# A change to a kernel

A Trainium2 kernel in raw Bass. Each change is traced through the code before it is run; then its result is given, and at the end why.

## The inputs

From the reference program:

~~~python
D_MODEL = 1024
BATCH = 1
SEQ = 512
DEPTH = 1
F32 = jnp.float32
EPS = 1e-6
MEM_LEN = 256
GRID_W = 64
CONV_W = 3
ML_HEADS = 4
ML_HEAD_DIM = 128
ML_WIDTH = ML_HEADS * ML_HEAD_DIM
ML_CHUNK = 64
NA_HEADS = 8
NA_HEAD_DIM = 64
NA_WIDTH = NA_HEADS * NA_HEAD_DIM
NA_WIN_ROWS_MAX = 8
NA_WIN_COLS = 16
XA_HEADS = 4
XA_HEAD_DIM = 128
XA_WIDTH = XA_HEADS * XA_HEAD_DIM
N_BRANCHES = 3
D_FF = 2816
IN_SPLITS = (ML_WIDTH, ML_WIDTH, ML_WIDTH, ML_WIDTH, 4 * ML_HEADS, 3 * NA_WIDTH, XA_WIDTH, N_BRANCHES * D_MODEL)
IN_WIDTH = sum(IN_SPLITS)
NEG_INIT = -1e30
DEPTH_2 = 2
N_A = DEPTH_2 // 2
N_B = DEPTH_2 - N_A
N_HEADS = 16
HEAD_DIM = D_MODEL // N_HEADS
Q_BLOCK = 128
_drawn_inputs = setup_inputs
def setup_inputs(seed=0):
    out = dict(first_inputs(seed))
    for name, value in second_inputs(seed + 1).items():
        if name != "x":
            out[name + "_2"] = value
    return out
def setup_inputs(seed=0):
    import zlib
    import numpy as np
    out = dict(_drawn_inputs(seed))
    spreads = {}
    factors = {'b_ml_igate': 8.0,
     'b_ml_conv': 7.156,
     'ml_norm_g': 2.826,
     'na_rpb': 5.397,
     'mem_norm_g': 8.0,
     'b_merge_gate': 8.0,
     'b_ffn_conv': 4.186,
     'attn_norm_2': 3.394,
     'ffn_norm_2': 5.395,
     'kv_norm_2': 28.728,
     'k_norm_2': 32.707,
     'q_norm_2': 27.253}
    for name, (base, spread) in spreads.items():
        noise = np.random.default_rng([zlib.crc32(name.encode()), seed]).standard_normal(out[name].shape)
        drawn = base * np.exp(spread * noise) if base else spread * noise
        out[name] = __import__('jax').numpy.asarray(drawn.astype(out[name].dtype))
    for name, factor in factors.items():
        out[name] = (out[name] * factor).astype(out[name].dtype)
    return out
~~~

## The kernel

This version passes the check below. Parts that the changes do not touch are left out, as marked.

~~~python
import numpy as np
import concourse.bass as bass
from concourse import mybir
F32 = mybir.dt.float32
F32R = mybir.dt.float32r
ALU = mybir.AluOpType
ACT = mybir.ActivationFunctionType
AX = mybir.AxisListType
P = 128
D = 1024
KB = D // P
S = 512
TB = S // P
M = 256
MB = M // P
F = 2816
FB = F // P
NSLOT = 4
UW = KB * P
EPS = 1e-6
NEG = -1e30
ML_H, XA_H, FA_PAIRS, NA_PAIRS = 4, 4, 8, 4
GRID = 64
RPB_R, RPB_C = 15, 31
RPB_W = GRID - 16 + RPB_C + GRID - 16
DOWN_KC = (8, 7, 7)
_COLS = [("mix_g", KB), ("mem_g", KB), ("mlc0", 8), ("mlc1", 8), ("mlc2", 8), ("mlb", 8), ("mlg", 4),
# ... lines 28 to 31 left out
COL, NCOL = {}, 0
# ... lines 33 to 35 left out
SLOTS = []
# ... lines 37 to 54 left out
UNITS = [u for u, _ in SLOTS if u is not None]
UIDX = {u: n for n, u in enumerate(UNITS)}
NATT = len(UNITS)
BIAS_AFTER = {("naq", 0): 0, ("naq", 1): 1, ("naq", 3): 2, ("mlq", 0): 3}
STEPS = [s for _, s in SLOTS if s is not None and s[0] in ("xa", "na")]
SIDX = {s: n for n, s in enumerate(STEPS)}
LEV = {}
VEV = {}
PRE, EXTRA = [], []
GATE_T = SLOTS.index((("gate", 0), ("xa", 0, 3)))
# ... lines 65 to 68 left out
    if _prev is not None and _prev[0] in ("memv", "nav", "mlv"):
# ... lines 70 to 80 left out
U, O = {}, {}
# ... lines 82 to 86 left out
UM, OM = U["merge"] - 6, O["merge"] - 6
FA_L = 7
# ... lines 89 to 92 left out
NUNITS = _u
HALF = ("mlq", "mlk", "mlo", "mg")
SPL = {"mem": 0, "x": 8, "out": 16, "down0": 24, "aout": 32, "down1": 40, "bout": 48}
NORM = {"mem": 0, "x": 1, "out": 2, "down0": 3, "aout": 4, "down1": 5, "bout": 6}
def two_blocks(nc, A, out):
    base = (nc.sbuf_base + 63) // 64 * 64
    top = [base]
    def fixed(name, shape, dt=F32):
        t = nc.alloc_sbuf_tensor_at(name, shape, dt, offset=top[0])
        n = 4
        for d in shape[1:]:
            n *= d
        top[0] += (n + 31) // 32 * 32
        return t
    X = fixed("X", [P, KB, S])
    XH = fixed("XH", [P, KB, S], F32R)
    XL = fixed("XL", [P, KB, S], F32R)
    RAW = fixed("RAW", [P, NSLOT, UW])
    WH = fixed("WH", [P, NSLOT, UW], F32R)
    WL = fixed("WL", [P, NSLOT, UW], F32R)
    R = fixed("R", [P, S])
    RM = fixed("RM", [P, M])
    SS = fixed("SS", [P, S])
    SQ = fixed("SQ", [P, S])
    TA = fixed("TA", [P, S])
    TC = fixed("TC", [P, S])
    TD = fixed("TD", [P, S])
    TE = fixed("TE", [P, S])
    ONES = fixed("ONES", [P, P])
    BLK = fixed("BLK", [P, P])
    IDN = fixed("IDN", [P, P])
    LO = fixed("LO", [P, P])
    UP = fixed("UP", [P, P])
    PAR = fixed("PAR", [P, NCOL])
    HB = fixed("HB", [P, 24])
    UT = fixed("UT", [P, TB, 64])
    EPSC = fixed("EPSC", [P, 2])
    GE = fixed("GE", [P, KB])
    MX = fixed("MX", [P, 2])
    NX = fixed("NX", [P, 2])
    RS = fixed("RS", [P, 2])
    RI = fixed("RI", [P, 2])
    zone = top[0]
    assert zone + 91 * 1024 <= nc.sbuf_usable_end, (zone, nc.sbuf_usable_end)
    def at(name, kib, shape, dt=F32):
        n = 4
        for d in shape[1:]:
            n *= d
        assert kib * 1024 + n <= 91 * 1024
        return nc.alloc_sbuf_tensor_at(name, shape, dt, offset=zone + int(kib * 1024))
    NM = at("NM", 90, [P, 2, P])
    Y = at("Y", 0, [P, 12, S])
    MEMT = at("MEMT", 0, [P, KB, M])
    SX = at("SX", 24, [P, 2, S])
    PT = at("PT", 28, [P, 2, S])
    PB = at("PB", 32, [P, 3, S])
    ZERO = at("ZERO", 32, [P, M])
    GU = at("GU", 34, [64, 2, S])
    Q = at("Q", 38, [P, 2, S])
    K = at("K", 42, [P, 2, S])
    V = at("V", 46, [P, 2, TB, P])
    SO = at("SO", 50, [P, 2, S])
    XQ = at("XQ", 38, [P, 4, S])
    MK = at("MK", 46, [P, 4, M])
    MV = at("MV", 50, [P, MB, 4 * P])
    GT = at("GT", 54, [64, 4, S])
    UE = at("UE", 54, [P, ML_H, 4, S])
    MH = at("MH", 62, [P, KB, M], F32R)
    ML = at("ML", 70, [P, KB, M], F32R)
    QN = at("QN", 62, [P, 2, S])
    KN = at("KN", 66, [P, 2, S])
    VN = at("VN", 70, [P, 2, TB, P])
    BN = at("BN", 74, [P, 2, 2, 14, GRID])
    FI = at("FI", 54, [P, 2, S])
    EG = at("EG", 76, [P, 6, S])
    YH = at("YH", 24, [P, 12, S], F32R)
    YL = at("YL", 48, [P, 12, S], F32R)
    GH = at("GH", 0, [P, KB, S], F32R)
    GL = at("GL", 72, [P, KB, S], F32R)
    FH = at("FH", 0, [P, FB, S], F32R)
    FL = at("FL", 44, [P, FB, S], F32R)
    AH = at("AH", 0, [P, KB, S], F32R)
    AL = at("AL", 16, [P, KB, S], F32R)
    FQ = at("FQ", 32, [P, 2, S])
    FK = at("FK", 36, [P, 2, S])
    FV = at("FV", 40, [P, 2, TB, P])
    FG = at("FG", 44, [P, 2, S])
    FX = at("FX", 48, [P, 2, S])
    FP = at("FP", 52, [P, 2, S])
    CB = at("CB", 56, [P, 2, 2, S])
    FY = at("FY", 64, [P, KB, S])
    FC = at("FC", 80, [16, 3, S])
    NMR = at("NMR", 86, [P, 2, P], F32R)
    IDR = at("IDR", 87, [P, P], F32R)
    UE_AT = (0, 3, 2, 1)
    bank = [nc.alloc_psum_tensor(f"bank{b}", [P, S], F32) for b in range(8)]
    LB = bank[0:2]
    SB = bank[2:4]
    TRB = bank[4:6]
    OB = bank[6:8]
    NB = bank[7]
    gates_d = nc.dram_tensor("gates_scratch", [2, 64, S], F32, kind="Internal").ap()
    fc_d = nc.dram_tensor("forget_scratch", [16, S], F32, kind="Internal").ap()
    sem = nc.alloc_semaphore
    raw_full = [sem(f"raw_full{s}") for s in range(NSLOT)]
    hi_ready, lo_ready, unit_done = sem("hi_ready"), sem("lo_ready"), sem("unit_done")
    lin_free = sem("lin_free")
    par_ready = sem("par_ready")
    x_in, par_in, mem_in, consts, masks = [sem(f"x_in{h}") for h in range(4)], sem("par_in"), sem("mem_in"), sem("consts"), sem("masks")
    sq_ready, split_ready = sem("sq_ready"), sem("split_ready")
    fin_sum = sem("fin_sum")
    norm_sum, r_ready = sem("norm_sum"), sem("r_ready")
    epi_done, half_act, v_src, v_ready = sem("epi_done"), sem("half_act"), sem("v_src"), sem("v_ready")
    extra_full = sem("extra_full")
    s_full, s_read, mx_ready, p_exp, p_ready = (sem(n) for n in ("s_full", "s_read", "mx_ready", "p_exp", "p_ready"))
    t_full, t_out, pv_done, o_free = sem("t_full"), sem("t_out"), sem("pv_done"), sem("o_free")
    bias_in = [sem("bias_in0"), sem("bias_in1")]
    bias_ready = sem("bias_ready")
    gate_dve, gate_act, gates_out, ue_in = sem("gate_dve"), sem("gate_act"), sem("gates_out"), sem("ue_in")
    e_arg, e_ready, ms_full, ms_read, mp_ready, mpv_done, nd_free = (
        sem(n) for n in ("e_arg", "e_ready", "ms_full", "ms_read", "mp_ready", "mpv_done", "nd_free"))
    h_ready, h_sq, h_sum, h_rs, y_arg, y_done = (sem(n) for n in ("h_ready", "h_sq", "h_sum", "h_rs", "y_arg", "y_done"))
    yh_ready, y_ready = sem("yh_ready"), sem("y_ready")
    mg_arg, mg_act, mrg, mrg_hi, mrg_lo = (sem(n) for n in ("mg_arg", "mg_act", "mrg", "mrg_hi", "mrg_lo"))
    conv_ready, glu_ready, ff_ready, ffh_ready, ffl_ready = (
        sem(n) for n in ("conv_ready", "glu_ready", "ff_ready", "ffh_ready", "ffl_ready"))
    a_ready, ah_ready, al_ready = sem("a_ready"), sem("ah_ready"), sem("al_ready")
    fgate_dve, fgate_act, fc_out = sem("fgate_dve"), sem("fgate_act"), sem("fc_out")
    cb_in = [sem("cb_in0"), sem("cb_in1")]
    q_raw, q_sq, q_sum, q_rs, fg_ready = (sem(n) for n in ("q_raw", "q_sq", "q_sum", "q_rs", "fg_ready"))
    f_src, f_trs, f_v, f_g, f_th, f_epi = (sem(n) for n in ("f_src", "f_trs", "f_v", "f_g", "f_th", "f_epi"))
    fs_full, fs_read, fmx, fp_exp, fp_ready, ft_full, ft_out, fpv, fo_free, fy = (
        sem(n) for n in ("fs_full", "fs_read", "fmx", "fp_exp", "fp_ready", "ft_full", "ft_out", "fpv", "fo_free",
                         "fy"))
    oh_ready, ol_ready = sem("oh_ready"), sem("ol_ready")
    out_done = sem("out_done")
    def col(name, n=0, rows=slice(0, P)):
        return PAR[rows, bass.ds(COL[name] + n, 1)]
    def blk(t, n):
        return t[:, bass.ds(n, 1), :].rearrange("p o s -> p (o s)")
    block = nc.Block()
    block.__enter__()
    @block.sync
    def _(sp):
        def load(u0, j, i, per, src, width):
            s = (u0 + j) % NSLOT
            if u0 + j >= NSLOT:
                sp.wait_ge(lo_ready, i * per + (u0 + j - NSLOT + 1))
            sp.dma_start(RAW[:, s, 0:width], src).then_inc(raw_full[s], 16)
        def stream(name, w, iters, per):
            with sp.Fori(0, iters) as i:
                for j in range(per):
                    load(U[name], j, i, per, w[bass.ds(i * per + j, 1), :, :].rearrange("o p n -> p (o n)"), UW)
        def stream_down(name, w):
            with sp.Fori(0, 2) as i:
                for j in range(12):
                    k0 = sum(DOWN_KC[:j % 3]) * P
                    kw = DOWN_KC[j % 3] * P
                    load(U[name], j, i, 12,
                         w[bass.ds(i * 4 + j // 3, 1), :, k0:k0 + kw].rearrange("o p n -> p (o n)"), kw)
        sp.dma_start(PAR[:], A["par"]).then_inc(par_in, 16)
        sp.dma_start(MEMT[:], A["mem"]).then_inc(mem_in, 16)
        for u in range(NATT):
            load(0, u, 0, 0, A["w_att"][u, :, :], UW)
            if u < 4:
                sp.dma_start(X[:, 2 * u:2 * u + 2, :], A["x"][:, 2 * u:2 * u + 2, :]).then_inc(x_in[u], 16)
            if UNITS[u] in BIAS_AFTER:
                p = BIAS_AFTER[UNITS[u]]
                if p == 0:
                    sp.wait_ge(unit_done, 8)
                if p >= 2:
                    sp.wait_ge(s_read, 2 * (SIDX[("na", p - 2, 3)] + 1))
                sp.dma_start(BN[:, p % 2, :, :, :], A["rpb"][p, :, :, :, :]).then_inc(bias_in[p % 2], 16)
            heads = {("mlq", 1): (0,), ("mlq", 2): (1, 2, 3)}.get(UNITS[u], ())
            if heads:
# ... lines 268 to 295 left out
        for p in range(FA_PAIRS + 1):
            for j in range(4):
                if p < FA_PAIRS:
                    load(U["fa"], 4 * p + j, 0, 0, A["w_fa"][4 * p + j, :, :], UW)
                if p >= 1 and j == 1:
                    pp = p - 1
# ... lines 302 to 311 left out
        for n in range(KB):
            sp.wait_ge(lin_free, O["down2"] + n + 3)
            sp.dma_start(out[n, :, :], X[:, n, :]).then_inc(out_done, 16)
        sp.wait_ge(out_done, 16 * KB)
    @block.gpsimd
    def _(pool):
        def lo(u0, j, i, per):
            s = (u0 + j) % NSLOT
            pool.wait_ge(hi_ready, i * per + (u0 + j + 1))
            nc.gpsimd.tensor_tensor(WL[:, s, :], RAW[:, s, :], WH[:, s, :].bitcast(F32), ALU.subtract)\
                .then_inc(lo_ready, 1)
        def los(name, iters, per):
            with pool.Fori(0, iters) as i:
                for j in range(per):
                    lo(U[name], j, i, per)
        for t, v in ((ONES, 1.0), (BLK, 0.0), (IDN, 0.0), (LO, 1.0), (UP, 1.0), (NM, 0.0), (EPSC, EPS), (ZERO, 0.0)):
            nc.gpsimd.memset(t[:], v).then_inc(consts, 1)
        pool.wait_ge(consts, 8)
# ... lines 330 to 382 left out
    def _(act):
        A_ = nc.scalar.activation
        def hi(u0, j, i, per):
            if not isinstance(i, int) or u0 + j + i * per < NUNITS:
                s = (u0 + j) % NSLOT
                act.wait_ge(raw_full[s], i * (16 * per // NSLOT) + 16 * ((u0 + j) // NSLOT + 1))
                if u0 + j >= NSLOT:
                    act.wait_ge(unit_done, i * per + (u0 + j - NSLOT + 1))
                A_(WH[:, s, :], RAW[:, s, :], ACT.Copy).then_inc(hi_ready, 1)
        AHEAD = 3
        LN_EXP = "natural_log_exp_and_others"
        def split(src, n, name, g, dst, width=S):
            c = SPL[name] + n
            if c >= 2:
                act.wait_ge(split_ready, c - 1)
            A_((SQ, TE)[c % 2][:, 0:width], src, ACT.Square)
            A_(dst, src, ACT.Identity, scale=g).then_inc(sq_ready, 1)
        def rstd(name, dst, width, inv):
            if name != "down0":
                act.preload_act_table_set(LN_EXP)
            act.wait_ge(norm_sum, NORM[name] + 1)
            A_(TE[:, 0:width], NB[:, 0:width], ACT.Ln, scale=inv, bias=EPSC[:, 0:1])
            act.drain()
            A_(dst, TE[:, 0:width], ACT.Exp, scale=-0.5).then_inc(r_ready, 1)
        act.preload_act_table_set(LN_EXP)
        act.wait_ge(par_in, 16)
# ... lines 409 to 411 left out
        def x_split(n):
            if n % 2 == 0:
                act.wait_ge(x_in[n // 2], 16)
            split(X[:, n, :], n, "x", col("mix_g", n), XH[:, n, :])
# ... lines 416 to 422 left out
        for t, (un, st) in enumerate(SLOTS):
# ... lines 424 to 442 left out
            if st and st[0] == "ml":
# ... lines 444 to 446 left out
                A_(SX[:, 0, P * s:S], SX[:, 0, P * s:S], ACT.Exp, scale=-1.0)
                A_(SX[:, 1, 0:P * (s + 1)], SX[:, 1, 0:P * (s + 1)], ACT.Exp, scale=-1.0).then_inc(e_ready, 1)
            if st and st[0] in ("ml", "end") and st[1] >= 1:
                h = st[1] - 1
# ... lines 451 to 453 left out
                if st[2] == 3:
# ... lines 455 to 457 left out
                    act.drain()
                    A_(TD[:], TD[:], ACT.Exp, scale=-0.5).then_inc(h_rs, 1)
            if un and un[0] in HALF:
                k = sum(1 for x in UNITS[:u] if x[0] in HALF)
                act.wait_ge(half_act, k + 1)
                if un[0] == "mlo":
                    A_(SO[:, un[1] % 2, :], TA[:], ACT.Tanh, scale=0.5).then_inc(y_arg, 1)
                elif un[0] == "mg":
                    q = un[1]
                    A_(EG[:, q, :], TA[:], ACT.Tanh, scale=0.5, bias=HB[:, q % 3 * 8 + q // 3:q % 3 * 8 + q // 3 + 1])\
                        .then_inc(y_arg, 1)
                else:
                    A_(TA[:], TC[:], ACT.Tanh, scale=0.5).then_inc(y_arg, 1)
            if t == GATE_T + 1:
                act.wait_ge(gate_dve, 1)
# ... lines 473 to 475 left out
                act.drain()
                A_(GT[:, 2, :], GT[:, 2, :], ACT.Ln, bias=ONES[0:64, 0:1]).then_inc(gate_act, 1)
            if t == GATE_T + 4:
                act.wait_ge(gate_dve, 2)
                A_(GU[:, 1, :], GU[:, 1, :], ACT.Exp, scale=-1.0).then_inc(gate_act, 1)
                act.wait_ge(gate_act, 2)
                act.dma_start(gates_d[0, :, :], GU[:, 0, :]).then_inc(gates_out, 16)
# ... lines 483 to 496 left out
        def merged_hi(i, n):
            act.wait_ge(mrg, i * 2 + (n + 1))
            A_(blk(GH, i * 2 + n), TA[:], ACT.Copy).then_inc(mrg_hi, 1)
# ... lines 500 to 503 left out
        with act.Fori(1, 4) as i:
            for n in range(2):
                for b in range(3):
                    hi(UM, 6 * n + b + AHEAD, i, 12)
                    act.wait_ge(mg_arg, i * 6 + (3 * n + b - 5))
                    A_(TC[:] if b == 0 else TD[:] if b == 1 else TE[:], TA[:], ACT.Tanh, scale=0.5,
                       bias=HB[:, bass.ds(i * 2 + (b * 8 + n), 1)]).then_inc(mg_act, 1)
                for b in range(3):
                    hi(UM, 6 * n + 3 + b + AHEAD, i, 12)
                merged_hi(i, n)
        def residual(name, iters, per, outs, gain, last=False, between=None):
            def body(i, at_end):
                for j in range(per):
                    if not (at_end and j + AHEAD >= per):
                        hi(U[name], j + AHEAD, i, per)
                    if (j + 1) % (per // outs) == 0:
                        n = j // (per // outs)
                        nn = i * outs + n
                        if not last:
                            act.wait_ge(lin_free, i * outs + (O[name] + n + 3))
                            act.wait_ge(split_ready, i * outs + (SPL[name] + n))
                            A_(blk(XH, nn), blk(X, nn), ACT.Identity, scale=col(gain, nn))
                            if name == "down0":
                                A_(TE[:], blk(X, nn), ACT.Square, scale=GE[:, bass.ds(nn, 1)])
                            A_(SQ[:], blk(X, nn), ACT.Square).then_inc(sq_ready, 1)
            if last:
                body(0, False)
                body(1, True)
            else:
# ... lines 533 to 535 left out
                if name == "down0":
                    act.preload_act_table_set(LN_EXP)
                    act.wait_ge(fin_sum, 1)
                    A_(TD[:], bank[6][:], ACT.Ln, scale=1.0 / D, bias=EPSC[:, 1:2])
                    act.wait_ge(norm_sum, NORM[name] + 1)
                    act.drain()
                    A_(SS[:], TD[:], ACT.Exp, scale=-0.5)
                if between:
                    between()
                rstd(name, R[:], S, 1.0 / D)
        def up(name, l, iters, fn):
            with act.Fori(0, iters) as i:
                for n in range(2):
                    hi(U[name], 2 * n + AHEAD, i, 4)
                    act.wait_ge(conv_ready, i * 2 + (FB * l + n + 1))
                    A_(TD[:], TC[:], fn).then_inc(glu_ready, 1)
                    hi(U[name], 2 * n + 1 + AHEAD, i, 4)
                    act.wait_ge(ff_ready, i * 2 + (FB * l + n + 1))
                    A_(blk(FH, i * 2 + n), TA[:], ACT.Copy).then_inc(ffh_ready, 1)
        residual("out", 2, 4, 4, "fg0")
        up("up0", 0, 11, ACT.Gelu_apprx_tanh)
        residual("down0", 2, 12, 4, "ag0")
        with act.Fori(0, 2) as i:
            for n in range(4):
                for r in range(3):
                    hi(U["ain"], 3 * n + r + AHEAD, i, 12)
                act.wait_ge(a_ready, i * 4 + (n + 1))
                A_(blk(AH, i * 4 + n), TA[:], ACT.Copy).then_inc(ah_ready, 1)
        residual("aout", 2, 4, 4, "fg1")
        up("up1", 1, 11, ACT.Silu)
        def other_split():
            act.wait_ge(unit_done, U["f"])
            with act.Fori(0, KB) as i:
                A_(blk(AH, i), blk(X, i), ACT.Identity, scale=col("ag1", i)).then_inc(ah_ready, 1)
        residual("down1", 2, 12, 4, "kvg", between=other_split)
        hi(U["f"], AHEAD, 0, 0)
        A_(NMR[:], NM[:], ACT.Copy)
        A_(IDR[:], IDN[:], ACT.Copy)
        act.drain()
        def o_split(n):
            act.wait_ge(fy, n + 1)
            if n == 0:
                act.wait_ge(unit_done, U["bout"])
            A_(AH[:, n, :], FY[:, n, :], ACT.Copy).then_inc(oh_ready, 1)
        for p in range(FA_PAIRS + 1):
            for s in range(4):
                if p < FA_PAIRS:
                    hi(U["fa"], 4 * p + s + AHEAD, 0, 0)
                if p >= 1:
                    g = 4 * (p - 1) + s
                    nk = P * (s + 1)
                    for j in range(2):
                        act.wait_ge(fmx, 2 * g + j + 1)
                        A_(FX[:, j, 0:nk], FX[:, j, 0:nk], ACT.Exp, bias=NX[:, j:j + 1],
                           accum_out=RS[:, j:j + 1]).then_inc(fp_exp, 1)
                if p < FA_PAIRS and s in (1, 2):
                    act.wait_ge(q_sum, 2 * p + s)
                    A_(TD[:], LB[(O["fa"] + FA_L * p + (1, 3)[s - 1]) % 2][:], ACT.Ln, scale=1.0 / 64,
                       bias=EPSC[:, 0:1])
                    act.drain()
                    A_(TD[:], TD[:], ACT.Exp, scale=-0.5).then_inc(q_rs, 1)
                if p < FA_PAIRS and s < 2:
                    act.wait_ge(q_raw, 2 * p + s + 1)
                    A_(SQ[:], TA[:], ACT.Square).then_inc(q_sq, 1)
                if p == 0 and s == 0:
                    act.wait_ge(fgate_dve, 1)
                    A_(FC[:, 2, :], FC[:, 2, :], ACT.Abs)
                    act.drain()
                    A_(FC[:, 2, :], FC[:, 2, :], ACT.Exp, scale=-1.0)
                    act.drain()
                    A_(FC[:, 2, :], FC[:, 2, :], ACT.Ln, bias=ONES[0:16, 0:1]).then_inc(fgate_act, 1)
                if p == 0 and s == 2:
                    act.wait_ge(fgate_dve, 2)
                    act.dma_start(fc_d[:, :], FC[:, 1, :]).then_inc(fc_out, 16)
                if p < FA_PAIRS and s == 3:
                    act.wait_ge(f_g, p + 1)
                    A_(TE[:], TC[:], ACT.Exp, scale=-1.0).then_inc(f_th, 1)
                    act.drain()
                    A_(TE[:], TE[:], ACT.Ln, bias=ONES[:, 0:1])
                    act.drain()
                    A_(FG[:, p % 2, :], TE[:], ACT.Exp, scale=-1.0).then_inc(fg_ready, 1)
                if p >= 1:
                    for j in range(2):
                        act.wait_ge(ft_full, 2 * g + j + 1)
                        if g >= 1:
                            act.wait_ge(fpv, 2 * g + j - 1)
                        A_(FP[:, j, 0:nk], TRB[j][:, 0:nk], ACT.Copy).then_inc(ft_out, 1)
                if p == FA_PAIRS and s >= 1:
                    o_split(2 * s - 2)
                    o_split(2 * s - 1)
        for n in (6, 7):
            o_split(n)
        residual("bout", 2, 4, 4, "fg2")
        up("up2", 2, 11, ACT.Silu)
        residual("down2", 2, 12, 4, None, last=True)
    @block.vector
    def _(dve):
        v = nc.vector
        def split(src, n, name, g, h, l, width=S, acc=SS):
            c = SPL[name] + n
            dve.wait_ge(sq_ready, c + 1)
            v.tensor_tensor(acc[:, 0:width], acc[:, 0:width], (SQ, TE)[c % 2][:, 0:width], ALU.add)
            v.scalar_tensor_tensor(out=l, in0=src, scalar=g, in1=h.bitcast(F32), op0=ALU.mult,
                                   op1=ALU.subtract).then_inc(split_ready, 1)
        dve.sem_inc(lin_free, 2)
        v.memset(SS[:], 0.0)
        v.memset(TD[:, 0:M], 0.0)
        dve.wait_ge(par_in, 16)
        v.tensor_scalar(HB[:], PAR[:, COL["bmg"]:COL["bmg"] + 24], 0.5, None, ALU.mult)
# ... lines 645 to 649 left out
        v.tensor_tensor(GE[:], fin, fin, ALU.mult)
        v.tensor_scalar(PAR[:, COL["qn"]:COL["qn"] + 1], PAR[:, COL["qn"]:COL["qn"] + 1], 0.125, None, ALU.mult)
        dve.drain().then_inc(par_ready, 1)
        for n in range(KB):
            split(MEMT[:, n, :], n, "mem", col("mem_g", n), MH[:, n, :], ML[:, n, :], M, TD)
            dve.drain()
        def x_split(n):
            split(X[:, n, :], n, "x", col("mix_g", n), XH[:, n, :], XL[:, n, :])
            dve.drain()
        def read_lin(ev, out_, in1, scalar=None):
            b = LB[LEV[ev] % 2]
            if scalar is None:
                v.tensor_tensor(out_, b[:, 0:in1.shape[1]], in1, ALU.mult).then_inc(lin_free, 1)
            else:
                v.scalar_tensor_tensor(out=out_, in0=b[:, 0:in1.shape[1]], scalar=scalar, in1=in1, op0=ALU.mult,
                                       op1=ALU.mult).then_inc(lin_free, 1)
        def conv3(c, taps, n, bias, off):
            mid = 0 - off
            w = [col(x, n) for x in taps]
            if bias is not None:
                v.tensor_scalar(TC[:], c[:], w[mid], col(bias, n), ALU.mult, ALU.add)
            else:
                v.tensor_scalar(TC[:], c[:], w[mid], None, ALU.mult)
            last = None
            for k in range(3):
# ... lines 675 to 678 left out
                if d < 0:
                    last = v.scalar_tensor_tensor(out=TC[:, -d:S], in0=c[:, 0:S + d], scalar=w[k],
                                                  in1=TC[:, -d:S], op0=ALU.mult, op1=ALU.add)
                else:
                    last = v.scalar_tensor_tensor(out=TC[:, 0:S - d], in0=c[:, d:S], scalar=w[k],
                                                  in1=TC[:, 0:S - d], op0=ALU.mult, op1=ALU.add)
            return last
        halfs = 0
        extras = 0
        MC = 0.25 * 128 ** -0.5
        for t, (un, st) in enumerate(SLOTS):
# ... lines 690 to 702 left out
            if st and st[0] in ("xa", "na"):
# ... lines 704 to 707 left out
                for j in range(2):
# ... lines 709 to 715 left out
                    v.tensor_tensor_reduce(out=SX[:, j, 0:nk], in0=SB[j][:, 0:nk], in1=b, scale=1.0, scalar=NEG,
                                           op0=ALU.add, op1=ALU.max, accum_out=MX[:, j:j + 1]).then_inc(s_read, 1)
                    dve.drain()
                    v.tensor_scalar(NX[:, j:j + 1], MX[:, j:j + 1], -1.0, None, ALU.mult).then_inc(mx_ready, 1)
# ... lines 720 to 752 left out
            if st and st[0] in ("ml", "end") and st[1] >= 1:
                h, s = st[1] - 1, st[2]
                if s == 0:
# ... lines 756 to 763 left out
                    v.tensor_copy(TE[:], bank[4][:])
                    v.tensor_copy(SS[:], bank[6][:]).then_inc(nd_free, 1)
                if s == 1:
                    dve.drain()
                    v.reciprocal(FI[:, 0, :], FI[:, 0, :])
                if s == 2:
# ... lines 770 to 773 left out
                    dve.drain()
                    v.tensor_tensor(FI[:, 0, :], FI[:, 0, :], FI[:, 1, :], ALU.add).then_inc(h_ready, 1)
            for e in PRE[t]:
                extras += 1
                dve.wait_ge(extra_full, extras)
                v.tensor_copy(TD[:], LB[LEV[e] % 2][:]).then_inc(lin_free, 1)
                dve.drain().then_inc(h_sum, 1)
                v.scalar_tensor_tensor(out=FI[:, 0, :], in0=SO[:, e[1] % 2, :], scalar=1.0, in1=FI[:, 0, :],
# ... lines 782 to 835 left out
            if t == GATE_T + 3:
# ... lines 837 to 841 left out
                dve.drain()
                v.tensor_tensor(GU[:, 1, :], GT[:, 2, :], GU[:, 0, :], ALU.add).then_inc(gate_dve, 1)
                dve.drain().then_inc(v_src, 1)
            for e in EXTRA[t]:
# ... lines 846 to 855 left out
                else:
                    d, w = UT[:], 4 * 64
                v.tensor_copy(d, b[:, 0:w].rearrange("p (t c) -> p t c", c=d.shape[2])).then_inc(lin_free, 1)
                dve.drain().then_inc(v_ready, 1)
            if PRE[t]:
# ... lines 861 to 866 left out
        for n in range(12):
            dve.wait_ge(yh_ready, n + 1)
            v.tensor_tensor(YL[:, n, :], Y[:, n, :], YH[:, n, :].bitcast(F32), ALU.subtract).then_inc(mrg_lo, 1)
        def merge_block(i, n, gates, u0, o0, j0):
            for b in range(3):
                g = gates[b]
                dve.wait_ge(unit_done, i * 12 + (u0 + j0 + b + 1))
                v.scalar_tensor_tensor(out=g, in0=g, scalar=1.0, in1=LB[(o0 + j0 + b) % 2][:],
                                       op0=ALU.add, op1=ALU.mult).then_inc(lin_free, 1)
                dve.drain()
                if b == 1:
# ... lines 878 to 887 left out
        with dve.Fori(1, 4) as i:
            for n in range(2):
                for b in range(3):
                    j = 6 * n + b
                    dve.wait_ge(unit_done, i * 12 + (UM + j + 1))
                    v.tensor_tensor(TA[:], LB[(OM + j) % 2][:], R[:], ALU.mult).then_inc(lin_free, 1)
                    dve.drain().then_inc(mg_arg, 1)
                    dve.wait_ge(mg_act, i * 6 + (3 * n + b - 5))
                merge_block(i, n, (TC[:], TD[:], TE[:]), UM, OM, 6 * n + 3)
        def residual(name, iters, per, outs, gain, last=False, between=None):
# ... lines 898 to 901 left out
            with dve.Fori(0, iters) as i:
                for n in range(outs):
                    nn = i * outs + n
                    dve.wait_ge(unit_done, i * per + (U[name] + (n + 1) * per // outs))
                    v.tensor_tensor(blk(X, nn), blk(X, nn), LB[(O[name] + n) % 2][:], ALU.add).then_inc(lin_free, 1)
                    if not last:
                        dve.drain()
                        dve.wait_ge(sq_ready, i * outs + (SPL[name] + n + 1))
                        v.tensor_tensor(SS[:], SS[:], SQ[:], ALU.add)
                        if name == "down0":
                            v.tensor_tensor(TC[:], TC[:], TE[:], ALU.add)
                        v.scalar_tensor_tensor(out=blk(XL, nn), in0=blk(X, nn), scalar=col(gain, nn),
                                               in1=blk(XH, nn).bitcast(F32), op0=ALU.mult, op1=ALU.subtract)\
                            .then_inc(split_ready, 1)
            if between:
                between()
            if not last:
                dve.wait_ge(r_ready, NORM[name] + 1)
        def up(name, l, iters, off, taps, bias):
            with dve.Fori(0, iters) as i:
                for n in range(2):
                    nn = i * 2 + n
                    dve.wait_ge(unit_done, i * 4 + (U[name] + 2 * n + 1))
                    v.tensor_tensor(TA[:], LB[0 if (O[name] % 2) == 0 else 1][:], R[:], ALU.mult)\
                        .then_inc(lin_free, 1)
                    dve.drain()
                    conv3(TA, taps, nn, bias, off).then_inc(conv_ready, 1)
                    dve.wait_ge(unit_done, i * 4 + (U[name] + 2 * n + 2))
                    v.tensor_tensor(TE[:], LB[1 if (O[name] % 2) == 0 else 0][:], R[:], ALU.mult)\
                        .then_inc(lin_free, 1)
                    dve.drain()
                    dve.wait_ge(glu_ready, i * 2 + (FB * l + n + 1))
                    v.tensor_tensor(TA[:], TE[:], TD[:], ALU.mult).then_inc(ff_ready, 1)
                    dve.wait_ge(ffh_ready, i * 2 + (FB * l + n + 1))
                    v.tensor_tensor(blk(FL, nn), TA[:], blk(FH, nn).bitcast(F32), ALU.subtract).then_inc(ffl_ready, 1)
# ... lines 937 to 940 left out
        with dve.Fori(0, 2) as i:
            for n in range(4):
                for r, dst in enumerate((TE, TD, TA)):
                    j = 3 * n + r
                    dve.wait_ge(unit_done, i * 12 + (U["ain"] + j + 1))
                    v.tensor_tensor(dst[:], LB[(O["ain"] + j) % 2][:], SS[:], ALU.mult).then_inc(lin_free, 1)
                v.scalar_tensor_tensor(out=blk(X, i * 4 + n), in0=blk(X, i * 4 + n), scalar=col("fin", i * 4 + n),
                                       in1=R[:], op0=ALU.mult, op1=ALU.mult)
                dve.drain()
                v.tensor_tensor(TA[:], TA[:], TD[:], ALU.mult)
                dve.drain()
                conv3(TA, ("ac0", "ac1", "ac2"), i * 4 + n, None, -2)
# ... lines 953 to 960 left out
        def other_split():
            with dve.Fori(0, KB) as i:
                dve.wait_ge(ah_ready, i + (KB + 1))
                v.scalar_tensor_tensor(out=blk(AL, i), in0=blk(X, i), scalar=col("ag1", i),
                                       in1=blk(AH, i).bitcast(F32), op0=ALU.mult, op1=ALU.subtract)\
                    .then_inc(al_ready, 1)
        residual("down1", 2, 12, 4, "kvg", between=other_split)
        dve.wait_ge(unit_done, U["f"] + 1)
        v.tensor_tensor(TA[0:16, :], LB[O["f"] % 2][0:16, :], R[0:16, :], ALU.mult).then_inc(lin_free, 1)
        dve.drain()
        v.tensor_scalar(TA[0:16, :], TA[0:16, :], col("bf", 0, slice(0, 16)), None, ALU.add)
        dve.drain()
        v.tensor_scalar(FC[:, 0, :], TA[0:16, :], 0.0, None, ALU.min)
        v.tensor_copy(FC[:, 2, :], TA[0:16, :]).then_inc(fgate_dve, 1)
        v.memset(TE[0:16, :], 1.0)
        dve.drain()
        def o_split(n):
            dve.wait_ge(oh_ready, n + 1)
            v.tensor_tensor(AL[:, n, :], FY[:, n, :], AH[:, n, :].bitcast(F32), ALU.subtract).then_inc(ol_ready, 1)
        def o_gate(pp):
            dve.wait_ge(fpv, 8 * (pp + 1))
            dve.wait_ge(fg_ready, pp + 1)
            v.tensor_tensor(FY[:, pp, :], OB[0][:], FG[:, pp % 2, :], ALU.mult).then_inc(fo_free, 1)
            dve.drain().then_inc(fy, 1)
        for p in range(FA_PAIRS + 1):
            o0 = O["fa"] + FA_L * p
            for s in range(4):
                if p >= 1:
                    pp = p - 1
                    g = 4 * pp + s
                    nk = P * (s + 1)
                    if s == 0:
                        dve.wait_ge(cb_in[pp % 2], 32 * (pp // 2 + 1))
                    for j in range(2):
                        dve.wait_ge(fs_full, 2 * g + j + 1)
                        if g >= 1:
                            dve.wait_ge(ft_full, 2 * g + j - 1)
                        v.tensor_tensor_reduce(out=FX[:, j, 0:nk], in0=SB[j][:, 0:nk], in1=CB[:, pp % 2, j, 0:nk],
                                               scale=1.0, scalar=NEG, op0=ALU.add, op1=ALU.max,
                                               accum_out=MX[:, j:j + 1]).then_inc(fs_read, 1)
                        dve.drain()
                        v.tensor_scalar(NX[:, j:j + 1], MX[:, j:j + 1], -1.0, None, ALU.mult).then_inc(fmx, 1)
                    for j in range(2):
                        dve.wait_ge(fp_exp, 2 * g + j + 1)
                        v.reciprocal(RI[:, j:j + 1], RS[:, j:j + 1])
                        dve.drain()
                        v.tensor_scalar(FX[:, j, 0:nk], FX[:, j, 0:nk], RI[:, j:j + 1], None, ALU.mult)\
                            .then_inc(fp_ready, 1)
                if p < FA_PAIRS:
                    if s in (1, 2):
                        dve.wait_ge(q_rs, 2 * p + s)
                        v.scalar_tensor_tensor(out=(FK if s == 1 else FQ)[:, p % 2, :], in0=TA[:],
                                               scalar=col("kn" if s == 1 else "qn"), in1=TD[:], op0=ALU.mult,
                                               op1=ALU.mult).then_inc(f_epi, 1)
                        dve.sem_inc(lin_free, 1)
                        dve.drain()
                    if s == 3:
                        dve.wait_ge(f_trs, p + 1)
                        v.tensor_copy(FV[:, p % 2, :, :], LB[(o0 + 5) % 2][:].rearrange("p (t c) -> p t c", c=P))\
                            .then_inc(lin_free, 1)
                        dve.drain().then_inc(f_v, 1)
                    dve.wait_ge(unit_done, U["fa"] + 4 * p + s + 1)
                    b = LB[(o0 + (0, 2, 4, 6)[s]) % 2]
                    if s < 2:
                        v.tensor_tensor(TA[:], b[:], R[:], ALU.mult).then_inc(lin_free, 1)
                        dve.drain().then_inc(q_raw, 1)
                        if p == 0 and s == 1:
                            dve.wait_ge(fgate_act, 1)
                            v.tensor_tensor(FC[:, 0, :], FC[:, 2, :], FC[:, 0, :], ALU.subtract)
                            dve.drain()
                            v.tensor_tensor_scan(FC[:, 1, :], TE[0:16, :], FC[:, 0, :], 0.0, ALU.mult, ALU.add)\
                                .then_inc(fgate_dve, 1)
                    elif s == 2:
                        if p:
                            dve.wait_ge(f_th, p)
                        v.tensor_tensor(TC[:], b[:], R[:], ALU.mult).then_inc(lin_free, 1)
                        dve.drain().then_inc(f_src, 1)
                    else:
                        v.tensor_tensor(TC[:], b[:], R[:], ALU.mult).then_inc(lin_free, 1)
                        dve.drain()
                        v.tensor_scalar(TC[:], TC[:], -87.0, None, ALU.max)
                        dve.drain().then_inc(f_g, 1)
                if p >= 2 and s == 0:
                    o_gate(p - 2)
                if p == FA_PAIRS and s >= 1:
                    o_split(2 * s - 2)
                    o_split(2 * s - 1)
        o_split(6)
        o_gate(7)
        o_split(7)
        residual("bout", 2, 4, 4, "fg2")
        up("up2", 2, 11, -2, ("fc20", "fc21", "fc22"), None)
        residual("down2", 2, 12, 4, None, last=True)
    @block.tensor
    def _(pe):
        mm = nc.tensor.matmul
        def unit(u0, j, i, per, kc, xh, xl, k0, dst, start=True, stop=True, width=S, ready=None, before_last=None):
            s = (u0 + j) % NSLOT
            pe.wait_ge(lo_ready, i * per + (u0 + j + 1))
            for k in range(kc):
                if before_last and k == kc - 1:
# ... lines 1062 to 1070 left out
        def norm(name, src, width, total):
            pe.wait_ge(split_ready, total)
            if NORM[name]:
                pe.wait_ge(r_ready, NORM[name])
            if name == "down0":
                mm(bank[6][:], ONES[:], TC[:], start=True, stop=True).then_inc(fin_sum, 1)
            mm(NB[:, 0:width], ONES[:], src, start=True, stop=True).then_inc(norm_sum, 1)
        pe.wait_ge(consts, 8)
        pe.wait_ge(masks, 1)
        def need(un):
            pe.wait_ge(epi_done, UIDX[un] + 1)
# ... lines 1082 to 1119 left out
        for t, (un, st) in enumerate(SLOTS):
# ... lines 1121 to 1152 left out
            for e in PRE[t]:
                pe.wait_ge(lin_free, LEV[e] + 1)
                pe.wait_ge(h_sq, e[1] + 1)
                mm(LB[LEV[e] % 2][:], ONES[:], SQ[:], start=True, stop=True).then_inc(extra_full, 1)
            if un:
                o = LEV[un]
                pe.wait_ge(lin_free, o + 1)
                if un[0] in ("memk", "memv"):
                    unit(0, UIDX[un], 0, 0, KB, MH, ML, 0, LB[o % 2], width=M,
# ... lines 1162 to 1169 left out
            for e in EXTRA[t]:
                o = LEV[e]
                pe.wait_ge(lin_free, o + 1)
                if e[1] == "gate":
                    pe.wait_ge(v_src, VEV[e[1:]] + 1)
# ... lines 1175 to 1183 left out
            if st and st[0] in ("xa", "na"):
                for j in range(2):
# ... lines 1186 to 1190 left out
                    last.then_inc(t_full, 1)
        def branch(u0, o0, j, i, b):
            pe.wait_ge(lin_free, i * 12 + (o0 + j + 1))
            unit(u0, j, i, 12, 4, YH, YL, (4, 0, 8)[b], LB[(o0 + j) % 2])
        pe.wait_ge(mrg_lo, 12)
        for j in range(6):
            branch(U["merge"], O["merge"], j, 0, j % 3)
        with pe.Fori(1, 4) as i:
            for j in range(12):
                if j % 6 < 3:
                    pe.wait_ge(lin_free, i * 12 + (OM + j + 1))
                    unit(UM, j, i, 12, KB, XH, XL, 0, LB[(OM + j) % 2])
                else:
                    branch(UM, OM, j, i, j % 6 - 3)
        def linear(name, iters, per, xh, xl, ready, norm_of=None, before_last=None):
            def body(i, first):
                for j in range(per):
                    pe.wait_ge(lin_free, i * per + (O[name] + j + 1))
                    if first and j == 0:
                        unit(U[name], j, i, per, KB, xh, xl, 0, LB[O[name] % 2], ready=ready,
                             before_last=before_last)
                        if norm_of:
                            norm(norm_of, SS[:], S, SPL[norm_of] + KB)
                    else:
                        unit(U[name], j, i, per, KB, xh, xl, 0, LB[(O[name] + j) % 2])
# ... lines 1216 to 1218 left out
        def down(name, l):
            with pe.Fori(0, 2) as i:
                for j in range(12):
                    if j % 3 == 0:
                        pe.wait_ge(lin_free, i * 4 + (O[name] + j // 3 + 1))
                    k0 = sum(DOWN_KC[:j % 3])
                    unit(U[name], j, i, 12, DOWN_KC[j % 3], FH, FL, k0, LB[(O[name] + j // 3) % 2],
                         start=j % 3 == 0, stop=j % 3 == 2, ready=(ffl_ready, FB * l + k0) if j < 3 else None)
        def after(name):
            return (split_ready, SPL[name])
# ... lines 1229 to 1234 left out
        down("down1", 1)
        pe.wait_ge(lin_free, O["f"] + 1)
        unit(U["f"], 0, 0, 0, KB, XH, XL, 0, LB[O["f"] % 2], ready=after("down1"))
        norm("down1", SS[:], S, SPL["down1"] + KB)
        def f_products(pp, s):
            g = 4 * pp + s
            for j in range(2):
                pe.wait_ge(ft_out, 2 * g + j + 1)
                if s == 0 and j == 0:
                    pe.wait_ge(f_v, pp + 1)
                    if pp:
                        pe.wait_ge(fo_free, pp)
                for k in range(s + 1):
                    last = mm(OB[0][64 * j:64 * j + 64, P * s:P * (s + 1)], FV[:, pp % 2, k, 64 * j:64 * j + 64],
                              FP[:, j, k * P:(k + 1) * P], start=k == 0, stop=k == s)
                last.then_inc(fpv, 1)
        for p in range(FA_PAIRS + 1):
            o0 = O["fa"] + FA_L * p
            for s in range(4):
                if p >= 1:
# ... lines 1255 to 1257 left out
                    if s == 0:
                        pe.wait_ge(f_epi, 2 * p)
                    for j in range(2):
                        if g >= 1:
# ... lines 1262 to 1269 left out
                if p < FA_PAIRS:
                    o = o0 + (0, 1, 3, 5)[s]
                    pe.wait_ge(lin_free, o + 1)
                    if s in (1, 2):
                        pe.wait_ge(q_sq, 2 * p + s)
                        mm(LB[o % 2][:], BLK[:], SQ[:], start=True, stop=True).then_inc(q_sum, 1)
                    if s == 3:
                        pe.wait_ge(f_src, p + 1)
# ... lines 1278 to 1281 left out
                    if s >= 1:
                        o += 1
                        pe.wait_ge(lin_free, o + 1)
                    xh, xl = ((XH, XL), (AH, AL), (XH, XL), (AH, AL))[s]
                    unit(U["fa"], 4 * p + s, 0, 0, KB, xh, xl, 0, LB[o % 2],
# ... lines 1287 to 1304 left out
def _units(w):
    k, n = w.shape
    return np.ascontiguousarray(w.reshape(k // P, P, n // P, P).transpose(2, 1, 0, 3).reshape(n // P, P, k))
def _cols(v):
    return np.asarray(v).reshape(-1, P).T
def kernel(**inp):
# ... lines 1311 to 1333 left out
    def pairs(w, parts):
        u = _units(w)
        n = len(u) // parts
        return np.ascontiguousarray(u.reshape(parts, n, P, -1).transpose(1, 0, 2, 3).reshape(parts * n, P, -1))
# ... lines 1338 to 1352 left out
    par = {"mix_g": g["mix_norm_g"][0], "mem_g": g["mem_norm_g"][0], "mlb": g["b_ml_conv"][0],
# ... lines 1354 to 1356 left out
           "kn": np.tile(g["k_norm_2"], 2), "qn": np.tile(g["q_norm_2"][0], 2)}
# ... lines 1358 to 1376 left out
    aps = {k: nc.dram_tensor("in_" + k, a.shape, F32, kind="ExternalInput").ap() for k, a in arrays.items()}
    out = nc.dram_tensor("out_x", (KB, P, S), F32, kind="ExternalOutput").ap()
# ... lines 1379 to 1382 left out
~~~

## The check

Each version is built for the chip and then run in the instruction-level simulator with its race detector on. The run must end, and the outputs must be finite and agree with the reference within bounds. A version can fail by a data race, a semaphore race, a deadlock, NaN or inf, wrong values, a read of memory that it has not written, or a refusal by the build. The simulator fills memory that was never written with NaN and refuses most reads of bytes that still belong to an earlier tile. The race detector takes semaphore waits and drains, with what follows from them, as order. Queue order serves between TensorE's matmuls and transposes, except in the row-tile case below; on another engine it does not order a compute instruction's write after an earlier compute instruction's read, whatever the distance. It also counts as data races, when nothing orders them, two engines on one PSUM bank and 32-partition quadrant, reads included; two matmuls from different row tiles of one tiling mode into one bank and quadrant; and two Pool instructions in which different Q7 cores both read or both write the same 16 partitions, the cores being counted from each operand's start partition. A wait on an engine's compute instruction covers its earlier compute instructions. Most reads of SBUF or PSUM bytes last written under another tensor's name are refused, padding included.

## Change 1, to the kernel above

~~~diff
--- before.py
+++ after.py
@@ -1008,11 +1008,22 @@
                             .then_inc(fp_ready, 1)
                 if p < FA_PAIRS:
                     if s in (1, 2):
+                        dve.wait_ge(q_sum, 2 * p + s)
+                        v.tensor_scalar(SS[:], LB[(o0 + (1, 3)[s - 1]) % 2][:], 1.0 / 64, EPSC[:, 0:1], ALU.mult,
+                                        ALU.add)
+                        dve.drain()
                         dve.wait_ge(q_rs, 2 * p + s)
-                        v.scalar_tensor_tensor(out=(FK if s == 1 else FQ)[:, p % 2, :], in0=TA[:],
-                                               scalar=col("kn" if s == 1 else "qn"), in1=TD[:], op0=ALU.mult,
-                                               op1=ALU.mult).then_inc(f_epi, 1)
                         dve.sem_inc(lin_free, 1)
+                        v.tensor_tensor(SS[:], SS[:], TD[:], ALU.mult)
+                        v.scalar_tensor_tensor(out=TA[:], in0=TA[:], scalar=col("kn" if s == 1 else "qn"),
+                                               in1=TD[:], op0=ALU.mult, op1=ALU.mult)
+                        dve.drain()
+                        v.tensor_tensor(SS[:], SS[:], TD[:], ALU.mult)
+                        dve.drain()
+                        v.tensor_scalar(SS[:], SS[:], -0.5, 1.5, ALU.mult, ALU.add)
+                        dve.drain()
+                        v.tensor_tensor((FK if s == 1 else FQ)[:, p % 2, :], TA[:], SS[:], ALU.mult)\
+                            .then_inc(f_epi, 1)
                         dve.drain()
                     if s == 3:
                         dve.wait_ge(f_trs, p + 1)
~~~

### Trace

1. The diff has one hunk, in the VectorE program, for `p < FA_PAIRS` and `s in (1, 2)`.
- Added: `dve.wait_ge(q_sum, 2 * p + s)`, then a `tensor_scalar` that reads PSUM `LB[(o0 + (1, 3)[s - 1]) % 2]` and `EPSC[:, 0:1]` and writes `SS`, then a drain.
- Kept: the `q_rs` wait. `dve.sem_inc(lin_free, 1)` now comes directly after that wait.
- Added: `SS *= TD`, an in-place `TA = TA * gain * TD`, a second `SS *= TD`, and `SS = -0.5 * SS + 1.5`, with drains.
- Moved: the write of `FK`/`FQ` with `f_epi` is now `TA * SS`.
- Touched: `bank[0:2]`, `SS`, `TA`, `TD`, `EPSC`, `FK`, `FQ`, `q_sum`, `q_rs`, `lin_free`, `f_epi`.

2. Which bank does the new read hit, and who writes it? TensorE has `o = o0 + (0, 1, 3, 5)[s]` and `mm(LB[o % 2][:], BLK[:], SQ[:], ...).then_inc(q_sum, 1)`. For s = 1, `o = o0 + 1`; for s = 2, `o = o0 + 3`. These are the indices of the new read. With `o0 = O["fa"] + 7p` and `c = O["fa"] % 2`, p = 0 uses bank `(c + 1) % 2` for both s, p = 1 uses bank `c`, p = 4 uses `(c + 1) % 2` and p = 7 uses `c`. `q_sum` rises twice per p: 1 and 2 at p = 0, 9 and 10 at p = 4, 15 and 16 at p = 7. The wait value `2p + s` gives the same numbers, so the read follows the matmul that fills the bank.

3. Who else reads that bank at that point? ScalarE has:
`act.wait_ge(q_sum, 2 * p + s)`
`A_(TD[:], LB[(O["fa"] + FA_L * p + (1, 3)[s - 1]) % 2][:], ACT.Ln, scale=1.0 / 64, bias=EPSC[:, 0:1])`
This is the same bank, all 128 partitions and all 512 columns, released by the same semaphore value. At p = 0, s = 1 both engines wait for `q_sum >= 1` and then read bank `(c + 1) % 2`.

4. Does anything put the VectorE read after the ScalarE read? ScalarE signals the end of its read only through `q_rs`, on the `Exp` after `act.drain()`. VectorE's `dve.wait_ge(q_rs, 2 * p + s)` stands after the new `tensor_scalar` and its drain. The earlier VectorE waits at p = 0, s = 1 are `unit_done >= U["fa"] + 1` from step s = 0 and `q_sum >= 1`. TensorE's `q_sum` increment follows `q_sq >= 1`, the ScalarE `Square` of step s = 0, which precedes the `Ln` in ScalarE's program. That chain covers ScalarE only up to the `Square`, and the `Ln` lies beyond it.

5. Does anything put the ScalarE read after the VectorE read? ScalarE at p = 0, s = 0 waits on `q_raw >= 1` and `fgate_dve >= 1`; both come from VectorE instructions that precede the new read. At s = 1 it runs `hi(U["fa"], 4, 0, 0)`, which waits on `raw_full` and `unit_done >= U["fa"] + 1`, the s = 0 unit. It then waits on `q_sum >= 1`. None of these follows from a VectorE instruction at or after the new `tensor_scalar`. The two reads are unordered in both directions.

6. Is a read against a read a fault here? The Trainium skill, PSUM — Partial Sum Buffer, states that two different engines on one bank and 32-partition quadrant raise a collision error, that a ScalarE read with a VectorE read is included, and that colliding readers mostly get wrong data. The check counts the same pair as a data race. The pair overlaps on all four quadrants, first at p = 0, s = 1.

7. Later trips. At p = 4, s = 1, VectorE first waits `fp_exp >= 2g + j + 1` with g = 13. Those `Exp` instructions sit before the `q_sum` wait in ScalarE's step, so they again fall short of the `Ln`. ScalarE's waits on `fmx` name VectorE instructions earlier than the new read. The last instance, p = 7, s = 2 with `q_sum >= 16`, has the same shape. The conflict recurs on all 16 instances.

8. Does the moved `lin_free` increment release the bank too soon? `sem_inc` runs on the sequencer, after the drain that completes VectorE's bank read and after `q_rs >= 2p + s`, which covers ScalarE's `Ln`. Both readers are finished when TensorE may rewrite the bank. The number of increments per step is still one. The previous `lin_free` increment, on `v.tensor_tensor(TA[:], b[:], R[:], ALU.mult)` of step s − 1, is followed by `dve.drain().then_inc(q_raw, 1)`, so the two increments keep their order.

9. Is `SS` free to overwrite? Its last outside reader is `norm("down1", SS[:], ...)` on TensorE, with `.then_inc(norm_sum, 1)`. ScalarE's `rstd` waits on `norm_sum` and increments `r_ready`, and VectorE's `residual` ends with `dve.wait_ge(r_ready, NORM[name] + 1)`. That wait precedes the new write. The next use is `SS += SQ` in `residual("bout")`. The start of `residual`, where `SS` would be reset, is left out.

10. Same-engine neighbours. The write of `SS` is drained before `SS *= TD`. That instruction and the `scalar_tensor_tensor` on `TA` share only the read of `TD`, and a drain follows them. Each later `SS` step has its own drain. The closing `dve.drain()` orders the last reads of `TA` and `SS` before `TA` is rewritten from `b` and before `SS` is rewritten on the next instance.

11. The new in-place write of `TA` against ScalarE's `A_(SQ[:], TA[:], ACT.Square).then_inc(q_sq, 1)`: `q_sq` gates the matmul, the matmul raises `q_sum`, and VectorE has waited on it. The write follows the read.

12. `TD` is now read one instruction later. At s = 1 the next ScalarE write of `TD` waits `q_sum >= 2p + 2`, which follows `q_sq`, which follows `q_raw >= 2p + 2`, raised by a drain after these reads. At s = 2 the next write at p + 1 follows `q_raw >= 2p + 3` by the same chain.

13. Operands, deadlock and values. The new `tensor_scalar` has one PSUM tensor input, an fp32 immediate and an fp32 `[P, 1]` pointer; `conv3` uses the two-scalar form, and VectorE may read PSUM. `EPSC` is written by the Pool `memset`, and TensorE's `consts >= 8` wait lies upstream of `q_sum`. The `q_sum` wait adds no cycle, since `q_rs >= 2p + s` already implied it. With m = sum/64 + eps and r = `TD`, the result is `TA * g * r * (1.5 - 0.5 * m * r * r)`, one Newton step for m^(-1/2), with a factor near 1. No space is added.

14. Weighing. Counts, `TA`, `TD` and the arithmetic close on printed lines, and so does `SS` except for the left-out start of `residual`. The bank read does not: VectorE and ScalarE read the same `LB` bank after the same `q_sum` value with no wait between them, and this lack of order holds on every schedule. The forecast is that the build accepts the kernel and the run fails with a data race, a PSUM bank conflict at p = 0, s = 1.

Verdict before the run: it fails with a data race (chance of passing: 3 in 100).

### Result

The version failed with a data race.

~~~text
PsumBankConflict: PSUM bank conflict (core 0): Activation READ(bank0) and the earlier DVE READ(bank0) both use PSUM bank 0, partitions 0-31, and nothing orders them: the earlier instruction is DVE instruction #1142 and engine Activation is only synchronized with DVE instructions through #1141.
Prior Instruction I-6599 : DVE TensorScalarPtr wait:S[q_sum]>=1 out=[dt.float32@SS_57_set:[[512, 128], [1, 512]]] in=[dt.float32@bank0_set:[[512, 128], [1, 512]], 0.015625, dt.float32@EPSC_71_set:[[2, 128], [1, 1]]] op0=AluOpType.mult reverse0=False op1=AluOpType.add reverse1=False apply_transpose=False is_tensor_scalar_addr=False is_scalar_tensor_tensor=False is_tensor_tensor_scan=False negate_second_output=False 
Current Instruction I-3481 : ACT Activation wait:S[q_sum]>=1 out=[dt.float32@TD_61_set:[[512, 128], [1, 512]]] in=[dt.float32@bank0_set:[[512, 128], [1, 512]], dt.float32@EPSC_71_set:[[2, 128], [1, 1]], 0.015625, 0] func=ActivationFunctionType.Ln 
~~~

## Trying a fix

Steps 3 to 5 already found this: Activation READ(bank0) is the `Ln` of I-3481, DVE READ(bank0) is the new `tensor_scalar` of I-6599, DVE #1142, and ScalarE knows VectorE only through #1141. A repair can place `q_rs` before the read and release `lin_free` after it.

~~~diff
--- before.py
+++ after.py
@@ -1010,9 +1010,8 @@
                     if s in (1, 2):
                         dve.wait_ge(q_sum, 2 * p + s)
+                        dve.wait_ge(q_rs, 2 * p + s)
                         v.tensor_scalar(SS[:], LB[(o0 + (1, 3)[s - 1]) % 2][:], 1.0 / 64, EPSC[:, 0:1], ALU.mult,
-                                        ALU.add)
+                                        ALU.add).then_inc(lin_free, 1)
                         dve.drain()
-                        dve.wait_ge(q_rs, 2 * p + s)
-                        dve.sem_inc(lin_free, 1)
                         v.tensor_tensor(SS[:], SS[:], TD[:], ALU.mult)
                         v.scalar_tensor_tensor(out=TA[:], in0=TA[:], scalar=col("kn" if s == 1 else "qn"),
~~~

`q_rs` rises on the `Exp` after the `Ln`, so the bank is read by one engine at a time in all 16 instances. The increment on the `tensor_scalar` then covers both readers before TensorE rewrites the bank; its count stays one per step. ScalarE needs nothing from VectorE between `q_sum` and `q_rs`, so no cycle appears. The remaining risk is the left-out start of `residual`, which likely resets `SS`, and small value differences. Chance of passing: 90 in 100.

The patched version passed the check.

The run confirms the forecast: no race is left, and the count of `lin_free`, the values and the use of `SS`, whose reset was guessed at left-out lines, pass; the patched version was not run on a chip. The patch cures the fault and keeps the Newton step. It gives up overlap of the bank read with the `Exp`; a separate semaphore on the `Ln` should keep that, but it was not tried. Moving `lin_free` onto the read was not tested alone.

## Why change 1 failed

The rule, stated by the check and by the Trainium skill, PSUM — Partial Sum Buffer: two engines may not use one bank and quadrant unordered, reads included. In the original kernel VectorE did not read the sums, and `lin_free` rose only after `q_rs`.

A chip would be harmed where the two reads overlap in time: by that page, overlapping ScalarE and VectorE reads raise `PSUM_COLLISION` and mostly return wrong data.

The trace in hindsight. The trace's forecast was right. Steps 3 to 6 decided it, and they hold. Step 12 miscounts in its first sentence: `TD` is now read by three VectorE instructions, the last of them two compute instructions later than the original read; its conclusion stands, since the drains before `q_raw` cover all three. The message fixes what step 2 left symbolic: `(c + 1) % 2` is 0 at p = 0, so `O["fa"]` is odd. The other three quadrants of step 6 and the other 15 instances of step 7 are not reported. Step 9 left the reset of `SS` before `residual("bout")` on left-out lines; the patched version writes `SS` the same way and passes, which settles that doubt in the simulator.

To carry over. When a change makes a second engine read a PSUM bank and 32-partition quadrant that another engine already reads, check that a wait, or a chain of waits, puts one reader after the other; both waiting on the matmul's semaphore orders neither against the other.
